# A change to a kernel

A Trainium2 kernel in Tile. Each change is traced through the code before it is run; then its result is given, and at the end why.

## The inputs

From the reference program:

~~~python
D_MODEL = 1024
BATCH = 1
SEQ = 256
DEPTH = 1
PLE_DIM = 256
EPS = 1e-6
GLA_HEADS = 4
GLA_DK = 64
GLA_DV = 128
GLA_LOWRANK = 16
GLA_TAU = 16.0
GLA_CHUNK = 64
DIFF_HEADS = 4
DIFF_DH = 64
DIFF_DV = 2 * DIFF_DH
ROPE_THETA = 500000.0
ROPE_DIM = DIFF_DH // 4
Q_BLOCK = 128
N_GROUPS = 4
EXPERTS_PER_GROUP = 8
N_EXPERTS = N_GROUPS * EXPERTS_PER_GROUP
TOP_K = 2
D_EXPERT = 256
SPLIT_SIZES = (
    GLA_HEADS * GLA_DK,
    GLA_HEADS * GLA_DK,
    GLA_HEADS * GLA_DV,
    GLA_HEADS * GLA_DV,
    GLA_LOWRANK,
    DIFF_HEADS * 2 * DIFF_DH,
    DIFF_HEADS * 2 * DIFF_DH,
    DIFF_HEADS * DIFF_DV,
    D_MODEL,
    D_MODEL,
)
D_IN = sum(SPLIT_SIZES)
kernel_name = "hybrid_gla_diffattn_hmoe_block"
~~~

The reference program's inputs, by name, type and shape:

~~~text
x: float32 [1, 256, 1024]
p: float32 [1, 1, 256, 256]
positions: int32 [1, 256]
attn_norm: float32 [1, 1024]
w_in: float32 [1, 1024, 5136]
w_a2: float32 [1, 16, 256]
b_a: float32 [1, 256]
gla_norm: float32 [1, 128]
lambda_q1: float32 [1, 64]
lambda_k1: float32 [1, 64]
lambda_q2: float32 [1, 64]
lambda_k2: float32 [1, 64]
diff_subln: float32 [1, 128]
w_branch_a: float32 [1, 512, 1024]
w_branch_b: float32 [1, 512, 1024]
w_out: float32 [1, 1024, 1024]
ffn_norm: float32 [1, 1024]
w_router_group: float32 [1, 1024, 4]
b_router_group: float32 [1, 4]
w_router_expert: float32 [1, 1024, 32]
b_router_expert: float32 [1, 32]
w_gate: float32 [1, 32, 1024, 256]
w_up: float32 [1, 32, 1024, 256]
w_down: float32 [1, 32, 256, 1024]
w_ple: float32 [1, 256, 1024]
ple_norm: float32 [1, 1024]
w_ple_gate: float32 [1, 1024, 1024]
final_norm: float32 [1024]
~~~

## The kernel

This version passes the check below. Parts that the changes do not touch are left out, as marked.

~~~python
from contextlib import ExitStack
import numpy as np
import concourse.bass as bass
import concourse.tile as tile
from concourse import mybir
from concourse.masks import make_identity
from concourse._compat import with_exitstack
F32 = mybir.dt.float32
F32R = mybir.dt.float32r
BF16 = mybir.dt.bfloat16
I32 = mybir.dt.int32
U32 = mybir.dt.uint32
AF = mybir.ActivationFunctionType
ALU = mybir.AluOpType
AX = mybir.AxisListType
PSUM = bass.MemoryType.PSUM
P = 128
T = 256
NT = T // P
D = 1024
KC = D // P
EPS = 1e-6
LAMBDA_INIT = 0.2
NEG = -3.0e38
NE = 32
CAP = 32
NQ = NE // 4
FE = 256
NSLOT = 22
NFREE = NSLOT - 11
ROWS = 4
EVERY = 3
W1, W2 = 4, 3
SG = 54
LG0, LG1, LG2 = 1, 1, 1
LATE = 2
WARM = 1, 2, 2, 2
LAG = 7
DUM1, DUM2, DUM3 = 2, 3, 0
C_GQK, C_GV, C_GR, C_AL = 0, 512, 1024, 1536
C_DQ, C_DK, C_DV, C_GA, C_GB = 1552, 2064, 2576, 3088, 4112
class Ordered:
    def __init__(self, tc, engine):
        self.tc, self.engine, self.on = tc, engine, True
    def __getattr__(self, name):
        def call(*args, **kwargs):
            ins = getattr(self.engine, name)(*args, **kwargs)
            return self.tc.keep_in_program_order(ins) if self.on else ins
        return call
@with_exitstack
def kernel_body(
    ctx, tc, x, p, positions, attn_norm, w_in, w_a2, b_a, gla_norm,
    lambda_q1, lambda_k1, lambda_q2, lambda_k2, diff_subln,
    w_branch_a, w_branch_b, w_out, ffn_norm, w_router_group, b_router_group,
    w_router_expert, b_router_expert, w_gate, w_up, w_down, w_ple, ple_norm,
    w_ple_gate, final_norm, out,
):
    nc = tc.nc
    w_in, w_a2, w_branch_a, w_branch_b, w_out = w_in[0], w_a2[0], w_branch_a[0], w_branch_b[0], w_out[0]
    w_gate, w_up, w_down, w_ple, w_ple_gate = w_gate[0], w_up[0], w_down[0], w_ple[0], w_ple_gate[0]
    xs, outs = x[0], out[0]
    cst = ctx.enter_context(tc.tile_pool(name="cst", bufs=1))
    slots = ctx.enter_context(tc.tile_pool(name="slots", bufs=1))
    psa = ctx.enter_context(tc.tile_pool(name="psa", bufs=4, space=PSUM))
    psb = ctx.enter_context(tc.tile_pool(name="psb", bufs=4, space=PSUM))
    stage, ext = ExitStack(), []
    wst = stage.enter_context(tc.tile_pool(name="wst", bufs=3))
    def slot(k, shape, dtype, name):
        return (ext[0] if k == NSLOT else slots).tile([P] + shape, dtype, tag=f"S{k}", name=name)
    def acc_bank(name):
        return psa.tile([P, 512], F32, tag="pa", name=name)
    def bank(name):
        return psb.tile([P, 512], F32, tag="pb", name=name)
    V, A, E, Y, Q = (Ordered(tc, e) for e in (nc.vector, nc.scalar, nc.tensor, nc.sync, nc.gpsimd))
    def col(t, a):
        return a[:, t:t + 1]
    xh = cst.tile([P, NT, D], F32, name="xh")
    tmp = slot(9, [2048], F32, "tmp")
    early = slot(6, [2048], F32, "early")
    xsq, g_attn, invf = early[:, 0:D], early[:, 1024:1032], early[:, 1032:1040]
    ang, rnd, tmpa = [early[:, 1080 + 16 * i:1096 + 16 * i].rearrange("p (t j) -> p t j", t=NT) for i in range(3)]
    posT, lsum = early[:, 1072:1074], early[:, 1074:1076]
    av, vecs = tmp[0:KC, 1664:1792], tmp[0:10, 1536:1664]
    posi, posf = tmp[0:NT, 1280:1408].bitcast(I32), tmp[0:NT, 1408:1536]
    wa2, alT = tmp[:, 1024:1280], tmp[:, 1792:2048]
    babc = tmp[:, 0:256]
    lams = tmp[:, 256:512].rearrange("p (i n) -> p i n", i=4)
    rts = tmp[:, 512:1024].rearrange("p (i h n) -> p i h n", i=4, h=16)
    def load_x(t, n):
        Y.dma_start(xh[:, t, n * 512:(n + 1) * 512], xs[t * P:(t + 1) * P, n * 512:(n + 1) * 512])
    load_x(0, 0)
    Y.dma_start(av, attn_norm[0].rearrange("(k p) -> k p", p=P))
    load_x(1, 0)
    Q.dma_start(posi, positions[0].rearrange("(t p) -> t p", p=P))
    wr = cst.tile([P, KC, 40], F32, name="wr")
    brt = cst.tile([P, 40], F32, name="brt")
    warm = cst.tile([P, 1], F32, name="warm")
    V.memset(warm, 0.0)
    A.activation(warm, warm, AF.Sin)
# ... lines 100 to 103 left out
    ident = cst.tile([P, P], F32, name="ident")
    make_identity(nc, ident)
    halfpi = cst.tile([P, 1], F32, name="halfpi")
    Q.memset(halfpi, float(np.float32(np.pi / 2)))
    for j in range(8):
        Q.memset(invf[:, j:j + 1], float(np.float32(500000.0 ** (-j / 8.0))))
    msk = slot(10, [4, P], F32, "msk")
    tri, tru, gmask = msk[:, 0, :], msk[:, 1, :], msk[:, 2:4, :]
    Q.memset(tri, 1.0 / 16.0)
    Q.affine_select(tri, tri, pattern=[[1, P]], compare_op=ALU.is_ge, fill=0.0, base=0, channel_multiplier=-1)
    Q.memset(tri[0:64, 64:128], 0.0)
    Q.memset(tru, 1.0 / 16.0)
    Q.affine_select(tru, tru, pattern=[[-1, P]], compare_op=ALU.is_gt, fill=0.0, base=0, channel_multiplier=1)
    Q.memset(tru[64:128, 0:64], 0.0)
    ind = cst.tile([P, 2], F32, name="ind")
# ... lines 119 to 122 left out
    Q.affine_select(gmask, gmask, pattern=[[0, 2], [1, P]], compare_op=ALU.is_ge, fill=0.0, base=0, channel_multiplier=-1)
    Q.memset(gmask[0:64, :, 64:128], 0.0)
    cmask = cst.tile([P, P], F32, name="cmask")
    Q.memset(cmask, 0.0)
    Q.affine_select(cmask, cmask, pattern=[[-1, P]], compare_op=ALU.is_ge, fill=NEG, base=0, channel_multiplier=1)
# ... lines 128 to 130 left out
    iota = cst.tile([P, NE], F32, name="iota")
    Q.iota(iota, pattern=[[1, NE]], base=0, channel_multiplier=0, allow_small_or_imprecise_dtypes=True)
    def rsqrt_steps(y, ss, scale):
        n = y.shape[-1]
        v = cst.tile([P, 8], F32, tag="rs_v", name="rs_v", bufs=2)[:, 0:n]
        a = cst.tile([P, 8], F32, tag="rs_a", name="rs_a", bufs=2)[:, 0:n]
        V.tensor_scalar(v, ss, scale, EPS, ALU.mult, ALU.add)
        yi = y.bitcast(I32)
        V.tensor_scalar(yi, v.bitcast(I32), 1, None, ALU.logical_shift_right)
        V.tensor_scalar(yi, yi, -1.0, float(0x5F3759DF), ALU.mult, ALU.add)
        V.tensor_scalar(v, v, -0.5, None, ALU.mult)
        for _ in range(3):
            yield 1
            if n == 1:
                V.scalar_tensor_tensor(a, y, v, y, ALU.mult, ALU.mult)
            else:
                V.tensor_tensor(a, y, y, ALU.mult)
                V.tensor_tensor(a, a, v, ALU.mult)
            V.scalar_tensor_tensor(y, a, 1.5, y, ALU.add, ALU.mult)
    def rsqrt(ss, n, scale, name):
        y = cst.tile([P, n], F32, tag=f"rs_{name}", name=f"{name}_y")
        for _ in rsqrt_steps(y, ss, scale):
            pass
        return y
    ring = list(range(11, NSLOT)) + [2, 5, 3, 6, 8, 7, 4, 9, 10, 1, 0, NSLOT]
    ring2 = ring[:15] + ring[19:-1]
    tiles = []
    for q in range(NQ):
        tiles += [("gu", q, i) for i in range(8)] + [("d", q, j) for j in range(4) if q < NQ - LATE]
# ... lines 160 to 162 left out
    order = iter(range(len(tiles)))
    def slot_of(i):
        return ring[i] if i < len(ring) else ring2[(i - len(ring)) % len(ring2)]
    halves = []
# ... lines 167 to 191 left out
    def split(hi, lo, src, gain):
        if gain is None:
            return (A.activation(hi, src, AF.Copy),
                    V.tensor_tensor(lo, src, hi.bitcast(F32), ALU.subtract))
        return (A.activation(hi, src, AF.Copy, scale=gain),
                V.scalar_tensor_tensor(lo, src, gain, hi.bitcast(F32), ALU.mult, ALU.subtract))
    xT = [slot(i, [KC, T], F32R, f"xT{i}") for i in range(2)]
    sinT = cst.tile([P, NT, 8], F32, name="sinT")
    cosT = cst.tile([P, NT, 8], F32, name="cosT")
    def wait(n):
        for _ in range(n):
            yield 1
    def small_loads():
        yield from wait(6)
        for dst, src in ((g_exp.rearrange("p (h r) -> p h r", r=ROWS), ffn_norm[0].rearrange("(h p r) -> p h r", p=P, r=ROWS)), (babc, b_a.to_broadcast([P, 256])), (vecs[0:8, :], ffn_norm[0].rearrange("(k p) -> k p", p=P)), (vecs[8:9, :], gla_norm), (vecs[9:10, :], diff_subln),
                         *((lams[:, j, :], l.to_broadcast([P, 64])) for j, l in enumerate((lambda_q1, lambda_k1, lambda_q2, lambda_k2)))):
            yield 1
            Y.dma_start(dst, src)
    def rope_steps():
# ... lines 211 to 213 left out
        pp = bank("pp")
        E.transpose(pp[:, 0:2], posf, ident[0:NT, 0:NT])
        V.tensor_copy(posT, pp[:, 0:2])
        for t in range(NT):
            Q.tensor_scalar(ang[:, t, :], invf, posT[:, t:t + 1], None, ALU.mult)
        MAGIC = 12582912.0
        Q.tensor_scalar(rnd, ang, float(np.float32(1.0 / (2 * np.pi))), MAGIC, ALU.mult, ALU.add)
        Q.tensor_scalar(rnd, rnd, MAGIC, None, ALU.subtract)
        c1 = 201.0 / 32.0
        c2 = 253.0 / 131072.0
        c3 = float(np.float32(2 * np.pi - c1 - c2))
        for c in (c1, c2, c3):
            Q.tensor_scalar(tmpa, rnd, -c, None, ALU.mult)
            Q.tensor_tensor(ang, ang, tmpa, ALU.add)
        Q.tensor_scalar(ang, ang, 3.1415925, -3.1415925, ALU.min, ALU.max)
        yield from wait(W2)
        A.activation(sinT, ang, AF.Sin)
        A.activation(ang, ang, AF.Abs)
        A.activation(cosT, ang, AF.Sin, scale=-1.0, bias=halfpi)
        yield 1
    pv = bank("pv")
    E.transpose(pv[:, 0:8], av, ident[0:8, 0:8])
    V.tensor_copy(g_attn, pv[:, 0:8])
    xps = {}
    def x_transposed(q):
        for t in range(NT):
            xps[q, t] = bank(f"pxT{t}{q}")
            for j in range(4):
                E.transpose(xps[q, t][:, j * P:(j + 1) * P], xh[:, t, (4 * q + j) * P:(4 * q + j + 1) * P], ident)
    def x_parts(k, ts=range(NT)):
        q, j = k // 4, k % 4
        if (q, 0) not in xps:
            x_transposed(q)
        for t in ts:
            split(xT[0][:, k, t * P:(t + 1) * P], xT[1][:, k, t * P:(t + 1) * P], xps[q, t][:, j * P:(j + 1) * P], g_attn[:, k:k + 1])
    scr = cst.tile([P, P], BF16, name="scr")
    ssx = cst.tile([P, NT], F32, name="ssx")
    rstd = []
    ready = []
    def until(what):
        while what not in ready:
            yield 1
    def x_norm():
        yield from wait(4)
        for t in range(NT):
            yield 1
            A.activation(xsq, xh[:, t, :], AF.Square, accum_out=ssx[:, t:t + 1])
        rstd.append(cst.tile([P, NT], F32, name="rstd"))
        yield 1
        yield from rsqrt_steps(rstd[0], ssx, 1.0 / D)
        yield 1
        A.activation(gqk[0], gqk_acc[0], AF.Copy, scale=col(0, rstd[0]))
        V.tensor_scalar(gqk[1], gqk_acc[1], col(1, rstd[0]), None, ALU.mult)
        ready.append("rstd")
    units, raws, parts, fill = [], {}, {}, list(range(NFREE))
    back, side = lanes = [[], []]
    def raw_load(i):
        if i < len(units) and i not in raws and i not in parts and i >= state["i"]:
            src, kc, n, name = units[i][0]
            raws[i] = wst.tile([P, kc, n], F32, tag="w_raw", name=f"{name}_r", bufs=4)
            Y.dma_start(raws[i], src.rearrange("(k p) n -> p k n", p=P))
    def part(i):
        if i < len(units) and i not in parts:
            src, kc, n, name = units[i][0]
            if i == 0:
                x_parts(0, [0])
            elif i < KC:
                x_parts(i)
            if units[i][3]:
                parts[i] = [wst.tile([P, kc, n], F32R, tag=f"w_{c}", name=f"{name}_{c}") for c in "hl"]
# ... lines 284 to 288 left out
    def step(n=1, lane=0):
        for _ in range(n):
            gens = lanes[lane]
            while gens:
                try:
                    waits[lane] = next(gens[0]) or 2
                    break
                except StopIteration:
                    gens.pop(0)
    def both(*gens):
        gens = list(gens)
        while gens:
            for g in list(gens):
                try:
                    next(g)
                except StopIteration:
                    gens.remove(g)
            yield 1
    def run(upto):
        while state["i"] < upto:
            i = state["i"]
            for a in range(5):
                raw_load(i + a)
                if a < 3:
                    part(i + a)
            units[i][1](parts.pop(i))
            state["i"] = i + 1
            part(i + 3)
            raw_load(i + 5)
            if units[i][2]:
                units[i][2]()
            for lane in range(2):
                waits[lane] -= 1
                if waits[lane] <= 0:
                    waits[lane] = 2
                    step(lane=lane)
            if i >= KC and i % EVERY == EVERY - 1:
                if fill and not halves:
                    fill.pop()
                    refill(whole=False)
                if halves:
                    Y.dma_start(*halves.pop(0))
    state = {"i": 0}
    waits = [2, 2]
    def mm3(acc, a, b, first, last):
        E.matmul(acc, a[0], b[0], start=first, stop=False)
        E.matmul(acc, a[1], b[0], start=False, stop=False)
        E.matmul(acc, a[0], b[1], start=False, stop=last)
    def stream(aT, nk, w, c0, name, done, mk=acc_bank):
        acc = []
        def emit(k):
            def f(ws):
                if k == 0:
                    acc.extend(mk(f"{name}_{t}") for t in range(NT))
                for t in range(NT):
                    mm3(acc[t], [a[:, k, t * P:(t + 1) * P] for a in aT], [w_[:, 0, :] for w_ in ws], k == 0, k == nk - 1)
            return f
        for k in range(nk):
            units.append(((w[k * P:(k + 1) * P, c0:c0 + 512], 1, 512, f"{name}_{k}"), emit(k),
                          (lambda: done(acc)) if k == nk - 1 else None, True))
    def proj(c0, dst, name, then=None):
        def done(acc):
            for t in range(NT):
                A.activation(dst[t], acc[t], AF.Copy, scale=col(t, rstd[0]))
            if then is not None:
                back.append(then())
        stream(xT, KC, w_in, c0, name, done)
    gq = slot(2, [4, 512], F32, "gq")
    gqk, gv = [gq[:, t, :] for t in range(NT)], [gq[:, 2 + t, :] for t in range(NT)]
    glc = slot(5, [2048], F32, "glc")
    xl = glc[:, 0:512].rearrange("p (t n) -> p t n", t=NT)
    la = glc[:, 512:1024].rearrange("p (t n) -> p t n", t=NT)
    eb = glc[:, 1024:1792].rearrange("p (i n) -> p i n", i=3)
    ke = glc[:, 1792:2048]
    gqk_acc = []
    stream(xT, KC, w_in, C_GQK, "gqk", gqk_acc.extend)
    for i in range(2):
        raw_load(i)
    for t in range(NT):
        load_x(t, 1)
    gains = cst.tile([P, 10], F32, name="gains")
    g_ffn, g_gla = gains[:, 0:8], gains[:, 8:9]
    g_exp = cst.tile([P, KC], F32, name="g_exp")
    g_diff = cst.tile([P, 1], F32, name="g_diff")
    nlam = cst.tile([P, 1], F32, name="nlam")
    def small_steps():
        pv = bank("pv2")
        E.transpose(pv[:, 0:10], vecs, ident[0:10, 0:10])
        V.tensor_copy(gains, pv[:, 0:10])
        V.tensor_scalar(g_diff, gains[:, 9:10], 1.0 - LAMBDA_INIT, None, ALU.mult)
        V.tensor_tensor(lams[:, 0::2, :], lams[:, 0::2, :], lams[:, 1::2, :], ALU.mult)
        V.tensor_reduce(lsum, lams[:, 0::2, :], AX.X, ALU.add)
        yield 1
        A.activation(lsum, lsum, AF.Exp)
        V.tensor_tensor(nlam, lsum[:, 1:2], lsum[:, 0:1], ALU.subtract)
        V.tensor_scalar(nlam, nlam, LAMBDA_INIT, None, ALU.subtract)
        yield 1
# ... lines 386 to 388 left out
    def forget(k0):
        def f(ws):
            if k0 == 0:
                pal.append(bank("pal"))
            for c in range(2):
                for k in range(4):
                    E.matmul(pal[0][32 * k:32 * k + 32, 0:T], ws[:, k, 0:32], xT[c][:, k0 + k, :].bitcast(F32),
                             start=k0 == c == 0, stop=k0 > 0 and c == 1)
            if k0:
                V.tensor_copy(alT, pal[0][:, 0:T])
        return f
    def log_gate():
        yield from until("rstd")
        for t in range(NT):
            pl = bank(f"pl{t}")
            E.matmul(pl[:, 0:256], alT[:, t * P:(t + 1) * P], wa2, start=True, stop=True)
            V.scalar_tensor_tensor(xl[:, t, :], pl[:, 0:256], col(t, rstd[0]), babc, ALU.mult, ALU.add)
        V.scalar_tensor_tensor(la, xl, -1.0, xl, ALU.mult, ALU.max)
        A.add_instruction(mybir.InstLoadActFuncSet(name=nc.get_next_instruction_name(), act_func_set_id=6))
        yield LG0
        A.activation(la, la, AF.Exp, scale=-1.0)
        yield LG1
        A.activation(la, la, AF.Ln, bias=1.0)
# ... lines 412 to 423 left out
    decT = cst.tile([P, 2, 2 * NT], F32, name="decT")
# ... lines 425 to 428 left out
    ssa = cst.tile([P, NT, 4], F32, name="ssa")
# ... lines 430 to 483 left out
            def intra(h, c=None):
                r = slice(0, P) if c is None else slice(64 * c, 64 * c + 64)
                E.matmul(po[r, h * P:(h + 1) * P], attT[t][:, h, r], gv[t][:, h * P:(h + 1) * P], start=h == 0,
                                 stop=h == 3 and c not in cs)
# ... lines 488 to 505 left out
    ssb = cst.tile([P, NT, 4], F32, name="ssb")
# ... lines 507 to 520 left out
    def diff_steps():
# ... lines 522 to 533 left out
        mx = cst.tile([P, NT, 8], F32, name="mx")
        sm = cst.tile([P, NT, 8], F32, name="sm")
# ... lines 536 to 556 left out
        def exps(t):
            for hc in range(8):
                A.activation(ss[t][:, hc, :], ss[t][:, hc, :], AF.Exp, scale=0.125, bias=mx[:, t, hc:hc + 1], accum_out=sm[:, t, hc:hc + 1])
                if hc % 2:
                    yield 1
        def weights(t):
            s = ss[t]
            V.reciprocal(sm[:, t], sm[:, t])
            V.tensor_scalar(sm[:, t, 4:8], sm[:, t, 4:8], nlam, None, ALU.mult)
            for h in range(4):
                V.tensor_scalar(s[:, 4 + h, :], s[:, 4 + h, :], sm[:, t, 4 + h:5 + h], None, ALU.mult)
                V.scalar_tensor_tensor(s[:, h, :], s[:, h, :], sm[:, t, h:h + 1], s[:, 4 + h, :], ALU.mult, ALU.add)
                yield 1
# ... lines 570 to 602 left out
    def gate_r(acc):
        for t in range(NT):
            A.activation(sr[t], acc[t], AF.Copy, scale=col(t, rstd[0]))
        back.append(head_steps(1))
    def gate_r_steps():
        sgr.append(slot(7, [NT, 512], F32, "sgr"))
        for t in range(NT):
            yield 1
            A.activation(sgr[0][:, t, :], sr[t], AF.Sigmoid)
    def gate_ab(b, n):
        def done(acc):
            if b == n == 0:
                side.append(gate_r_steps())
                side.append(head_steps(0))
            for t in range(NT):
                A.activation(sg[t][:, b, n * 512:(n + 1) * 512], acc[t], AF.Sigmoid, scale=col(t, rstd[0]))
        return done
    oTs, sgr = {}, []
    def head_steps(b):
        o, ss = ((oa, ssa), (ob, ssb))[b]
        r = cst.tile([P, 4 * NT], F32, name=f"ro{b}")
        yield from rsqrt_steps(r, ss.rearrange("p t h -> p (t h)"), 1.0 / P)
        for t in range(NT):
            (Q, V)[b].tensor_tensor(o[t], o[t], r[:, 4 * t:4 * t + 4].unsqueeze(2).to_broadcast([P, 4, P]), ALU.mult)
            if b == 0:
                Q.tensor_tensor(o[t], o[t], sr[t].rearrange("p (h v) -> p h v", h=4), ALU.mult)
                Q.tensor_tensor(o[t], o[t], sgr[0][:, t, :].rearrange("p (h v) -> p h v", h=4), ALU.mult)
            yield 1
        if b == 0:
            yield 5
        oT = slot((7, 4)[b], [2, 4, T], F32R, f"oT{b}")
        oTs[b] = oT
        for t in range(NT):
            pt = bank(f"poT{t}{b}")
            for h in range(4):
                E.transpose(pt[:, h * P:(h + 1) * P], o[t][:, h, :], ident)
            sl = [oT[:, i, :, t * P:(t + 1) * P] for i in range(2)]
            split(sl[0], sl[1], pt.rearrange("p (h t) -> p h t", h=4), (g_gla, g_diff)[b])
            yield 2 - b
    stream(xT, KC, w_in, C_GR, "gr", gate_r)
    for n in range(2):
        for b in range(2):
            stream(xT, KC, w_in, (C_GA, C_GB)[b] + n * 512, f"sg{b}{n}", gate_ab(b, n))
    run(SG)
    A.activation(warm, warm, AF.Sigmoid)
    run(len(units) - 12)
    Q.memset(wr[:, :, 4:8], 0.0)
    Q.memset(brt[:, 4:8], NEG)
    Y.dma_start(wr[:, :, 0:4], w_router_group[0].rearrange("(k p) g -> p k g", p=P))
    Y.dma_start(wr[:, :, 8:40], w_router_expert[0].rearrange("(k p) g -> p k g", p=P))
    Q.tensor_tensor(wr, wr, g_ffn.unsqueeze(2).to_broadcast([P, KC, 40]), ALU.mult)
    Y.dma_start(brt[:, 0:4], b_router_group.to_broadcast([P, 4]))
    Y.dma_start(brt[:, 8:40], b_router_expert.to_broadcast([P, NE]))
    run(len(units) - 4)
    for lane in (1, 0):
        while lanes[lane]:
            step(lane=lane)
    fill.extend(range(2))
    mT = []
    def branch(b, n):
        def done(acc):
            for t in range(NT):
                sl = sg[t][:, b, n * 512:(n + 1) * 512]
                V.tensor_tensor(sl, acc[t], sl, ALU.mult)
            if b == 1:
                back.append(merge_steps(n))
        return done
    def merge_steps(n):
        if n == 0:
            mT.extend(slot(i, [KC, T], F32R, f"mT{i}") for i in range(2))
        for t in range(NT):
            sl = sg[t][:, 0, n * 512:(n + 1) * 512]
            V.tensor_tensor(sl, sl, sg[t][:, 1, n * 512:(n + 1) * 512], ALU.add)
        yield 3
        for t in range(NT):
            pt = bank(f"pmT{t}{n}")
            for j in range(4):
                k = 4 * n + j
                E.transpose(pt[:, j * P:(j + 1) * P], sg[t][:, 0, k * P:(k + 1) * P], ident)
            sl = [mT[i][:, 4 * n:4 * n + 4, t * P:(t + 1) * P] for i in range(2)]
            split(sl[0], sl[1], pt.rearrange("p (k t) -> p k t", k=4), None)
            yield
        if n == 1:
            fill.extend(range(2))
    for n in range(2):
        for b, w in enumerate((w_branch_a, w_branch_b)):
            stream([oTs[b][:, i] for i in range(2)], 4, w, n * 512, f"y{b}{n}", branch(b, n), (acc_bank, bank)[n * b])
    accw = []
    def out_unit(k, n):
        def f(ws):
            if k == 0 and n == 0:
                accw.extend([acc_bank(f"wo{m}_{t}") for m in range(2)] for t in range(NT))
            if k == KC - 1 and n == 0:
                accw.append(ws)
                return
            ms = [(n, ws)] if k < KC - 1 else [(0, accw.pop()), (1, ws)]
            for t in range(NT):
                for m, w in ms:
                    mm3(accw[t][m], [a[:, k, t * P:(t + 1) * P] for a in mT], [w_[:, 0, :] for w_ in w], k == 0, k == KC - 1)
        return f
    for k in range(KC):
        for n in range(2):
            units.append(((w_out[k * P:(k + 1) * P, n * 512:(n + 1) * 512], 1, 512, f"wo{n}_{k}"), out_unit(k, n),
                          (lambda: fill.extend(range(2))) if (k, n) == (1, 1) else None, True))
    run(len(units))
    while back:
        step()
    ss2 = cst.tile([P, NT, 2], F32, name="ss2")
    ph1 = {}
    def h1_half(t, n):
        sl = xh[:, t, n * 512:(n + 1) * 512]
        V.tensor_tensor(sl, accw[t][n], sl, ALU.add)
        ph1[t, n] = bank(f"ph1T{t}{n}")
        for j in range(4):
            k = 4 * n + j
            E.transpose(ph1[t, n][:, j * P:(j + 1) * P], xh[:, t, k * P:(k + 1) * P], ident)
    def h1_square(t, n):
        A.activation(accw[t][n], xh[:, t, n * 512:(n + 1) * 512], AF.Square, scale=1.0 / 32, accum_out=ss2[:, t, n:n + 1])
    for t in range(NT):
        for n in range(2):
            h1_half(t, n)
# ... lines 724 to 726 left out
    ext.append(ctx.enter_context(tc.tile_pool(name="ext", bufs=1)))
    refill(3 + len(fill))
    del fill[:]
    Y.on = False
    wk = ctx.enter_context(tc.tile_pool(name="wk", bufs=1))
    misc = wk.tile([P, D], F32, name="misc")
    hTb, pwb, hsb = misc[:, 0:512].rearrange("p (a s) -> p a s", a=4), misc[:, 512:768], misc[:, 768:1024]
    wrf = wr.rearrange("p k n -> p (k n)")
    late_s = []
    def xg_tile(name):
        return wk.tile([P, KC, P], F32, tag="xg", name=name)
    def ys_tile(q):
        if q < 2:
            return wk.tile([P, D], F32, tag="xg", name=f"ys{q}")
        if not late_s:
            late_s.append(slot(NSLOT, [4, 512], F32, "late"))
        return late_s[0][:, 0:2, :].rearrange("p a b -> p (a b)")
    onesb = wk.tile([P, P], BF16, name="onesb")
    Q.memset(onesb, 1.0)
    trib = scr
    Q.affine_select(trib, onesb, pattern=[[1, P]], compare_op=ALU.is_ge, fill=0.0, base=0, channel_multiplier=-1)
    def transposed(dst, t, name):
        for q in range(2):
            pt = bank(f"{name}{t}{q}")
            for j in range(4):
                k = 4 * q + j
                E.transpose(pt[:, j * P:(j + 1) * P], xh[:, t, k * P:(k + 1) * P], ident)
            V.tensor_tensor(dst[:, 4 * q:4 * q + 4, :], pt.rearrange("p (k t) -> p k t", k=4),
                                    g_ffn[:, 4 * q:4 * q + 4].unsqueeze(2).to_broadcast([P, 4, P]), ALU.mult)
    lg = wk.tile([P, NT, 40], F32, name="lg")
    Mb = wk.tile([P, NT, NE], BF16, name="Mb")
    comb = wrf[:, 0:64].rearrange("p (t e) -> p t e", t=NT)
    rk = wk.tile([P, NT, NE], F32, name="rk")
    h1T = [xg_tile("h1T0"), misc.rearrange("p (k s) -> p k s", k=KC)]
    prs = [acc_bank(f"pr{t}") for t in range(NT)]
    rstd2 = wk.tile([P, NT], F32, name="rstd2")
    mhalf = wk.tile([P, 1], F32, name="mhalf")
    Q.memset(mhalf, -0.5)
    def inv_root(y, ms):
        V.scalar_tensor_tensor(y, ms[0], EPS, ms[1], ALU.add, ALU.add)
        Q.tensor_tensor(y, y, mhalf, ALU.pow)
    for t in range(NT):
# ... lines 769 to 774 left out
        inv_root(col(t, rstd2), (ss2[:, t, 0:1], ss2[:, t, 1:2]))
        for k in range(KC):
            E.matmul(prs[t][:, 0:40], h1T[t][:, k, :], wr[:, k, :], start=k == 0, stop=k == KC - 1)
    def sm(shape, name, dt=F32):
        return wk.tile([P] + shape, dt, name=f"r_{name}")
# ... lines 780 to 782 left out
    pk = bank("pk")
    dfs, pqs, pgs = {}, {}, {}
    def one_hot(q, t):
        if q not in dfs:
            dfs[q] = wk.tile([P, NT, 4, CAP], BF16, tag="df", name=f"df{q}")
            pqs[q] = wk.tile([P, NT, 4 * CAP], F32, tag="pq", name=f"pq{q}")
        df = dfs[q][:, t]
        yield V.tensor_tensor(df, rk[:, t, 4 * q:4 * q + 4].unsqueeze(2).to_broadcast([P, 4, CAP]),
                              iota[:, 0:CAP].unsqueeze(1).to_broadcast([P, 4, CAP]), ALU.subtract)
        yield V.tensor_scalar(pqs[q][:, t, :], df.rearrange("p e s -> p (e s)"), 1.0, col(t, rstd2), ALU.is_equal, ALU.mult)
    def gather(q, t):
        if q not in pgs:
            pgs[q] = [bank(f"pxg{q}{kk}") for kk in range(2)]
        for kk in range(2):
            for j in range(4):
                E.matmul(pgs[q][kk][:, j * P:(j + 1) * P], xh[:, t, kk * 512 + j:(kk + 1) * 512:ROWS], pqs[q][:, t, :],
                         start=t == 0 and j == 0, stop=t == NT - 1 and j == 3)
                yield 1
    def route(t):
        yield V.scalar_tensor_tensor(lg[:, t, :], prs[t][:, 0:40], col(t, rstd2), brt, ALU.mult, ALU.add)
        yield V.max(g8[:, t, :], lg[:, t, 0:8])
        yield V.max_index(gi8[:, t, :], g8[:, t, :], lg[:, t, 0:8])
        yield V.tensor_tensor(pen[:, t, :], iota[:, 0:4], gi8[:, t, 0:1].to_broadcast([P, 4]), ALU.not_equal)
        yield V.scalar_tensor_tensor(em[:, t, :].rearrange("p (g j) -> p g j", g=4), pen[:, t, :].unsqueeze(2).to_broadcast([P, 4, 8]),
                                     NEG, lg[:, t, 8:40].rearrange("p (g j) -> p g j", g=4), ALU.mult, ALU.add)
        yield V.max(e8[:, t, :], em[:, t, :])
        yield V.max_index(ei8[:, t, :], e8[:, t, :], em[:, t, :])
        yield V.tensor_tensor(oh[:, t], iota.unsqueeze(1).to_broadcast([P, 2, NE]), ei8[:, t, 0:2].unsqueeze(2).to_broadcast([P, 2, NE]),
                              ALU.is_equal)
        yield V.tensor_tensor(Mb[:, t, :], oh[:, t, 0, :], oh[:, t, 1, :], ALU.add)
        sl = pk[:, t * NE:(t + 1) * NE]
        for u in range(t):
            E.matmul(sl, onesb, Mb[:, u, :], start=u == 0, stop=False)
        E.matmul(sl, trib, Mb[:, t, :], start=t == 0, stop=True)
        ready.append(f"pk{t}")
        keep_warm((DUM2, DUM3)[t])
        yield V.tensor_tensor(rk[:, t, :], sl, Mb[:, t, :], ALU.mult)
        yield from one_hot(0, t)
        for i, _ in enumerate(gather(0, t)):
            if i:
                yield from until("pk1")
    def keep_warm(n):
        idle = bank("idle") if n else None
        for _ in range(n):
            E.matmul(idle[:, 0:P], ident, ident, start=True, stop=True)
    keep_warm(DUM1)
    routes = [route(t) for t in range(NT)]
# ... lines 830 to 835 left out
    def late():
# ... lines 837 to 840 left out
        for t in range(NT):
            A.activation(gex, lg[:, t, 0:8], AF.Exp, bias=ngm[:, t, :], accum_out=gp[:, t:t + 1])
            A.activation(pe[:, t, :], e8[:, t, 0:2], AF.Exp, bias=nem[:, t, :], accum_out=pw[:, t:t + 1])
        V.tensor_tensor(pw, pw, gp, ALU.mult)
        V.reciprocal(pw, pw)
        V.tensor_tensor(pe, pe, pw.unsqueeze(2).to_broadcast([P, NT, 2]), ALU.mult)
        V.tensor_tensor(oh, oh, pe.unsqueeze(3).to_broadcast([P, NT, 2, NE]), ALU.mult)
        V.tensor_tensor(comb, oh[:, :, 0, :], oh[:, :, 1, :], ALU.add)
    def counts():
        pc = bank("pc")
        for t in range(NT):
            E.matmul(pc[:, 0:NE], onesb, Mb[:, t, :], start=t == 0, stop=t == NT - 1)
        cmax = wk.tile([P, 1], F32, name="cmax")
        over = wk.tile([P, 1], I32, name="over")
        V.tensor_reduce(cmax, pc[:, 0:NE], AX.X, ALU.max)
        V.tensor_scalar(over, cmax, CAP + 0.5, None, ALU.is_gt)
        return over
    def overflow():
        flag = nc.values_load(counts()[0:1, 0:1], min_val=0, max_val=1)
        with tc.If(flag > 0):
# ... lines 861 to 863 left out
            for t in range(NT):
                transposed(hx[t], t, "ov_x")
            pb4 = [bank(f"ov_p{i}") for i in range(4)]
            wt2 = late_s[0][:, 0, :]
            hT, hh = hTb.rearrange("p (f t) s -> p f (t s)", f=2), hsb
            with tc.For_i(0, NE, 1) as e:
                for k in range(KC):
                    for c, w in enumerate((w_gate, w_up)):
                        Q.dma_start(wt2[:, c * FE:(c + 1) * FE],
                                          w[bass.ds(e, 1), k * P:(k + 1) * P, :].rearrange("e p f -> p (e f)"))
                    for t in range(NT):
                        E.matmul(pb4[t], hx[t][:, k, :], wt2, start=k == 0, stop=k == KC - 1)
                for t in range(NT):
                    A.activation(hh, pb4[t][:, 0:FE], AF.Silu, scale=col(t, rstd2))
                    V.scalar_tensor_tensor(hh, pb4[t][:, FE:], col(t, rstd2), hh, ALU.mult, ALU.mult)
                    V.tensor_scalar(hh, hh, cw[:, t, bass.ds(e, 1)], None, ALU.mult)
                    pt = pb4[2 + t]
                    for f in range(2):
                        E.transpose(pt[:, f * P:(f + 1) * P], hh[:, f * P:(f + 1) * P], ident)
                    V.tensor_copy(hT[:, :, t * P:(t + 1) * P], pt[:, 0:256].rearrange("p (f t) -> p f t", f=2))
                for n in range(2):
                    for f in range(2):
                        Q.dma_start(wt2, w_down[bass.ds(e, 1), f * P:(f + 1) * P, n * 512:(n + 1) * 512]
                                          .rearrange("e p f -> p (e f)"))
                        for t in range(NT):
                            E.matmul(yp[t][n], hT[:, f, t * P:(t + 1) * P], wt2, start=False, stop=False)
    kept = []
    def ple_steps():
        pin_s, rows = slot(ring[15], [4, 512], F32, "pin"), slot(ring[16], [2, D], F32, "rows")
        pin = pin_s[:, 0, :].rearrange("p (t n) -> p t n", t=NT)
        pT = pin_s[:, 1, :].rearrange("p (k t) -> p k t", k=2)
        wpl, ple = slot(ring[17], [2, D], F32, "wpl"), slot(ring[18], [NT, D], F32, "ple")
        Y.dma_start(pin, p[0, 0].rearrange("(t p) n -> p t n", p=P))
        norms = [pin_s[32 * i:32 * i + 1, 2:4, :] for i in range(2)]
        Y.dma_start(norms[0].rearrange("p a b -> p (a b)"), ple_norm)
        Y.dma_start(norms[1].rearrange("p a b -> p (a b)"), final_norm.unsqueeze(0))
        Y.dma_start(wpl, w_ple.rearrange("(k p) n -> p k n", p=P))
        one = cmask[0:64, :]
        Q.memset(one, 1.0)
        yield
        pt = bank("ppT")
        for t in range(NT):
            for k in range(2):
                E.transpose(pt[:, k * T + t * P:k * T + (t + 1) * P], pin[:, t, k * P:(k + 1) * P], ident)
        V.tensor_copy(pT.rearrange("p k t -> p (k t)"), pt)
        yield
        for i in range(2):
# ... lines 911 to 915 left out
        sse = wk.tile([P, NT, 2], F32, name="sse")
# ... lines 917 to 929 left out
    yp = []
# ... lines 931 to 941 left out
        for kk in range(0, KC, 4):
# ... lines 943 to 954 left out
            wts = [wtiles.pop(("gu", q, 4 * h + j)) for j in range(4)]
# ... lines 956 to 964 left out
        hs = hsb
# ... lines 966 to 968 left out
        pt = bank(f"phT{q}")
# ... lines 970 to 996 left out
    for q in range(NQ - LATE):
        experts_in(q)
        hT = hTs[q]
        py = [bank(f"py{q}{n}") for n in range(2)]
# ... lines 1001 to 1011 left out
        if q == 0:
            yp.extend([acc_bank(f"y{t}{n}") for n in range(2)] for t in range(NT))
        for t in range(NT):
            for n in range(2):
                E.matmul(yp[t][n], hT[:, 2 + t, :], ys[:, n * 512:(n + 1) * 512], start=q == 0, stop=q == NQ - LATE - 1)
        if q == 2:
            overflow()
# ... lines 1019 to 1021 left out
    while back:
        step()
    rows, ple = kept
    one1 = wk.tile([P, 1], F32, name="one1")
    Q.memset(one1, 1.0)
    last_h, last_o = misc[:, 0:512], slot(NSLOT, [2 * LATE, P], F32R, "oT_last")
    for c in range(LATE):
        q = NQ - LATE + c
        hTs[q] = last_h[:, c * 256:(c + 1) * 256].rearrange("p (a s) -> p a s", a=2)
        oTs_[q] = last_o[:, 2 * c:2 * c + 2, :]
        wsl[q] = wk.tile([P, 1], F32, name=f"wsl{q}")
    for q in range(NQ - LATE, NQ):
        experts_in(q)
    for t in range(NT):
        for n in range(2):
            sl = xh[:, t, n * 512:(n + 1) * 512]
            V.tensor_tensor(sl, yp[t][n], sl, ALU.add)
    V.on = A.on = E.on = Q.on = True
    h2T = [slot((ring[15], ring[17])[c], [KC, T], F32R, f"h2T{c}") for c in range(2)]
    first = tiles.index(("gu", NQ - 1, 6))
    ysb = wk.tile([P, 2, 2, 256], F32R, tag="xg", name="ys_last")
    pg, wgs = {}, {}
    def outs_of(c, i):
        return [ysb[:, (LATE * i + c) % 2, j, :] for j in range(2)]
    def down(c, i):
        q = NQ - LATE + c
        wt, py = wtiles.pop(("dq", q, i)), bank(f"pyq{c}{i}")
        for f in range(2):
            for e in range(4):
                E.matmul(py[32 * e:32 * e + 32, 0:256], hTs[q][:, f, 32 * e:32 * e + 32], wt[:, 2 * e + f, :],
                         start=f == 0, stop=f == 1)
        split(*outs_of(c, i), py[:, 0:256], None)
    def scatter(c, i):
        if c == 0:
            pzs[i] = bank(f"pz{i}")
        for t in range(NT):
            for j, y in enumerate(outs_of(c, i)):
                E.matmul(pzs[i][:, t * 256:(t + 1) * 256], oTs_[NQ - LATE + c][:, t, :], y,
                         start=c == t == j == 0, stop=c == LATE - 1 and t == j == 1)
        if c == LATE - 1:
            sl = xh[:, :, i * 256:(i + 1) * 256]
            V.tensor_tensor(sl, pzs[i].rearrange("p (t n) -> p t n", t=NT), sl, ALU.add)
    def wg_parts(i):
        raw = wtiles.pop(("wg", 0, i))
        wgs[i] = [slot(slot_of(first + 2 * i + c), [2, D], F32R, f"wg{i}{c}") for c in range(2)]
        for k in range(2):
            A.activation(wgs[i][0][:, k, :], raw[:, k, :], AF.Copy)
        return [lambda k=k: V.tensor_tensor(wgs[i][1][:, k, :], raw[:, k, :], wgs[i][0][:, k, :].bitcast(F32), ALU.subtract)
                for k in range(2)]
    def turn(i):
        pt = bank(f"ph2T{i}")
        for j in range(2):
            for t in range(NT):
                E.transpose(pt[:, j * T + t * P:j * T + (t + 1) * P], xh[:, t, (2 * i + j) * P:(2 * i + j + 1) * P], ident)
        los = wg_parts(i)
        los[0]()
        split(*[h[:, 2 * i:2 * i + 2, :].rearrange("p k t -> p (k t)") for h in h2T], pt, None)
        los[1]()
    def gate(i, k, c, t, n):
        if (t, n) not in pg:
            pg[t, n] = acc_bank(f"pg{t}{n}")
        E.matmul(pg[t, n], h2T[c == 1][:, 2 * i + k, t * P:(t + 1) * P], wgs[i][c == 2][:, k, n * 512:(n + 1) * 512],
                 start=i == k == c == 0, stop=i == 3 and k == 1 and c == 2)
    pzs = {}
# ... lines 1086 to 1090 left out
    for i in range(3):
# ... lines 1092 to 1094 left out
        for count, then in order:
            for _ in range(count):
                gate(*g.pop(0))
            if then:
                then()
    sgs = slot(slot_of(first + 9), [NT, D], F32, "sgs")
    sso = [[wk.tile([P, 1], F32, name=f"sso{t}{j}") for j in range(2 + t)] for t in range(NT)]
    ro = [wk.tile([P, 1], F32, name=f"ro_{t}") for t in range(NT)]
    pieces = [(0, 0, 512, 0), (0, 512, 1024, 1), (1, 0, 512, 0), (1, 512, 768, 1), (1, 768, 1024, 2)]
    def sig(p_):
        t, a, b, j = p_
        A.activation(sgs[:, t, a:b], pg[t, a // 512][:, a % 512:a % 512 + b - a], AF.Sigmoid)
    def mul(p_, engine=V):
        t, a, b, j = p_
        engine.tensor_tensor(sgs[:, t, a:b], sgs[:, t, a:b], ple[:, t, a:b], ALU.mult)
    def add(p_):
        t, a, b, j = p_
        V.tensor_tensor(xh[:, t, a:b], xh[:, t, a:b], sgs[:, t, a:b], ALU.add)
    def square(p_):
        t, a, b, j = p_
        A.activation(pg[t, a // 512][:, a % 512:a % 512 + b - a], xh[:, t, a:b], AF.Square, scale=1.0 / 32, accum_out=sso[t][j])
    def square_v(p_):
        t, a, b, j = p_
        V.scalar_tensor_tensor(pg[0, 0][:, 0:b - a], xh[:, t, a:b], 1.0 / D, xh[:, t, a:b], ALU.mult, ALU.mult,
                               accum_out=sso[t][j])
    def normed(t, n, engine=Q):
        cs = slice(n * 512, (n + 1) * 512)
        engine.tensor_tensor(sgs[:, t, cs], xh[:, t, cs], rows[:, 1, cs], ALU.mult)
    def scaled(t, a, b):
        sl = sgs[:, t, a:b]
        A.activation(sl, sl, AF.Copy, scale=ro[t])
        Y.dma_start(outs[t * P:(t + 1) * P, a:b], sl)
    def finished(t, a, b):
        sl = xh[:, t, a:b]
        V.scalar_tensor_tensor(sl, sl, ro[t], rows[:, 1, a:b], ALU.mult, ALU.mult)
        Y.dma_start(outs[t * P:(t + 1) * P, a:b], sl)
    def root(t):
        if t:
            V.tensor_tensor(sso[t][0], sso[t][0], sso[t][1], ALU.add)
        inv_root(ro[t], (sso[t][0], sso[t][-1]))
    for banks in (((0, 0), (0, 1)), ((1, 0),), ((1, 1),)):
        for c in range(3):
            for t, n in banks:
                for k in range(2):
                    gate(3, k, c, t, n)
    b00, b01, b10, h0, h1 = pieces
    for f, *a in ((sig, b00), (mul, b00), (sig, b01), (mul, b01, Q), (add, b00), (sig, b10), (square, b00), (mul, b10), (normed, 0, 0),
                  (add, b01), (sig, h0), (sig, h1), (square, b01), (add, b10), (mul, h0), (root, 0), (mul, h1), (normed, 0, 1),
                  (add, h0), (square, b10), (add, h1), (scaled, 0, 0, 512), (square, h0), (square_v, h1), (root, 1), (normed, 1, 0, V),
                  (scaled, 0, 512, 1024), (scaled, 1, 0, 512), (finished, 1, 512, 768), (finished, 1, 768, 1024)):
        f(*a)
_INS = ['x', 'p', 'positions', 'attn_norm', 'w_in', 'w_a2', 'b_a', 'gla_norm', 'lambda_q1', 'lambda_k1',
        'lambda_q2', 'lambda_k2', 'diff_subln', 'w_branch_a', 'w_branch_b', 'w_out', 'ffn_norm',
        'w_router_group', 'b_router_group', 'w_router_expert', 'b_router_expert', 'w_gate', 'w_up', 'w_down',
        'w_ple', 'ple_norm', 'w_ple_gate', 'final_norm']
_OUTS = [((1, 256, 1024), 'float32')]
def kernel(**inputs):
# ... lines 1152 to 1158 left out
    for name in _INS:
        a = _np.ascontiguousarray(inputs[name])
        arrays[f"in_{name}_dram"] = a
        args.append(nc.dram_tensor(f"in_{name}_dram", a.shape, _mybir.dt.from_np(a.dtype), kind="ExternalInput").ap())
    for i, (shape, dtype) in enumerate(_OUTS):
        dt = _mybir.dt.from_np(_np.dtype(dtype))
        args.append(nc.dram_tensor(f"out_{i}_dram", shape, dt, kind="ExternalOutput").ap())
# ... lines 1166 to 1171 left out
~~~

## The check

Each version is built for the chip and then run in the instruction-level simulator with its race detector on. The run must end, and the outputs must be finite and agree with the reference within bounds. A version can fail by a data race, a semaphore race, a deadlock, NaN or inf, wrong values, a read of memory that it has not written, or a refusal by the build. The simulator fills memory that was never written with NaN and refuses most reads of bytes that still belong to an earlier tile. Tile gives a tile its slot at its first write; tiles of one tag take their slots in the order in which the code first writes them, while other ready work may be reordered; a deadlock over slots is found when the kernel is built.

## Change 1, to the kernel above

~~~diff
--- before.py
+++ after.py
@@ -67,6 +67,10 @@
     wst = stage.enter_context(tc.tile_pool(name="wst", bufs=3))
     def slot(k, shape, dtype, name):
         return (ext[0] if k == NSLOT else slots).tile([P] + shape, dtype, tag=f"S{k}", name=name)
+    def by_rows(a):
+        return a.rearrange("q (p r) -> q p r", r=ROWS)
+    def by_runs(a):
+        return a.rearrange("q (r p) -> q p r", r=ROWS)
     def acc_bank(name):
         return psa.tile([P, 512], F32, tag="pa", name=name)
     def bank(name):
@@ -75,6 +79,7 @@
     def col(t, a):
         return a[:, t:t + 1]
     xh = cst.tile([P, NT, D], F32, name="xh")
+    xn = slot(NSLOT - 1, [NT, D], F32, "xn")
     tmp = slot(9, [2048], F32, "tmp")
     early = slot(6, [2048], F32, "early")
     xsq, g_attn, invf = early[:, 0:D], early[:, 1024:1032], early[:, 1032:1040]
@@ -87,7 +92,7 @@
     lams = tmp[:, 256:512].rearrange("p (i n) -> p i n", i=4)
     rts = tmp[:, 512:1024].rearrange("p (i h n) -> p i h n", i=4, h=16)
     def load_x(t, n):
-        Y.dma_start(xh[:, t, n * 512:(n + 1) * 512], xs[t * P:(t + 1) * P, n * 512:(n + 1) * 512])
+        Y.dma_start(xn[:, t, n * 512:(n + 1) * 512], xs[t * P:(t + 1) * P, n * 512:(n + 1) * 512])
     load_x(0, 0)
     Y.dma_start(av, attn_norm[0].rearrange("(k p) -> k p", p=P))
     load_x(1, 0)
@@ -239,7 +244,7 @@
         for t in range(NT):
             xps[q, t] = bank(f"pxT{t}{q}")
             for j in range(4):
-                E.transpose(xps[q, t][:, j * P:(j + 1) * P], xh[:, t, (4 * q + j) * P:(4 * q + j + 1) * P], ident)
+                E.transpose(xps[q, t][:, j * P:(j + 1) * P], xn[:, t, (4 * q + j) * P:(4 * q + j + 1) * P], ident)
     def x_parts(k, ts=range(NT)):
         q, j = k // 4, k % 4
         if (q, 0) not in xps:
@@ -257,7 +262,7 @@
         yield from wait(4)
         for t in range(NT):
             yield 1
-            A.activation(xsq, xh[:, t, :], AF.Square, accum_out=ssx[:, t:t + 1])
+            A.activation(xsq, xn[:, t, :], AF.Square, accum_out=ssx[:, t:t + 1])
         rstd.append(cst.tile([P, NT], F32, name="rstd"))
         yield 1
         yield from rsqrt_steps(rstd[0], ssx, 1.0 / D)
@@ -366,6 +371,10 @@
         raw_load(i)
     for t in range(NT):
         load_x(t, 1)
+    for n in range(2):
+        for t in range(NT):
+            cs = slice(n * 512, (n + 1) * 512)
+            Q.tensor_copy(by_runs(xh[:, t, cs]), by_rows(xn[:, t, cs]))
     gains = cst.tile([P, 10], F32, name="gains")
     g_ffn, g_gla = gains[:, 0:8], gains[:, 8:9]
     g_exp = cst.tile([P, KC], F32, name="g_exp")
@@ -648,9 +657,11 @@
     run(len(units) - 12)
     Q.memset(wr[:, :, 4:8], 0.0)
     Q.memset(brt[:, 4:8], NEG)
-    Y.dma_start(wr[:, :, 0:4], w_router_group[0].rearrange("(k p) g -> p k g", p=P))
-    Y.dma_start(wr[:, :, 8:40], w_router_expert[0].rearrange("(k p) g -> p k g", p=P))
-    Q.tensor_tensor(wr, wr, g_ffn.unsqueeze(2).to_broadcast([P, KC, 40]), ALU.mult)
+    for h in range(2):
+        hs = slice(h * 512, (h + 1) * 512)
+        Y.dma_start(wr[:, 4 * h:4 * h + 4, 0:4], w_router_group[0][hs, :].rearrange("(p r) g -> p r g", r=ROWS))
+        Y.dma_start(wr[:, 4 * h:4 * h + 4, 8:40], w_router_expert[0][hs, :].rearrange("(p r) g -> p r g", r=ROWS))
+    Q.tensor_tensor(wr, wr, g_exp.unsqueeze(2).to_broadcast([P, KC, 40]), ALU.mult)
     Y.dma_start(brt[:, 0:4], b_router_group.to_broadcast([P, 4]))
     Y.dma_start(brt[:, 8:40], b_router_expert.to_broadcast([P, NE]))
     run(len(units) - 4)
@@ -710,8 +721,8 @@
     ss2 = cst.tile([P, NT, 2], F32, name="ss2")
     ph1 = {}
     def h1_half(t, n):
-        sl = xh[:, t, n * 512:(n + 1) * 512]
-        V.tensor_tensor(sl, accw[t][n], sl, ALU.add)
+        sl = by_runs(xh[:, t, n * 512:(n + 1) * 512])
+        V.tensor_tensor(sl, by_rows(accw[t][n]), sl, ALU.add)
         ph1[t, n] = bank(f"ph1T{t}{n}")
         for j in range(4):
             k = 4 * n + j
@@ -752,7 +763,7 @@
                 k = 4 * q + j
                 E.transpose(pt[:, j * P:(j + 1) * P], xh[:, t, k * P:(k + 1) * P], ident)
             V.tensor_tensor(dst[:, 4 * q:4 * q + 4, :], pt.rearrange("p (k t) -> p k t", k=4),
-                                    g_ffn[:, 4 * q:4 * q + 4].unsqueeze(2).to_broadcast([P, 4, P]), ALU.mult)
+                                    g_exp[:, 4 * q:4 * q + 4].unsqueeze(2).to_broadcast([P, 4, P]), ALU.mult)
     lg = wk.tile([P, NT, 40], F32, name="lg")
     Mb = wk.tile([P, NT, NE], BF16, name="Mb")
     comb = wrf[:, 0:64].rearrange("p (t e) -> p t e", t=NT)
@@ -795,7 +806,8 @@
             pgs[q] = [bank(f"pxg{q}{kk}") for kk in range(2)]
         for kk in range(2):
             for j in range(4):
-                E.matmul(pgs[q][kk][:, j * P:(j + 1) * P], xh[:, t, kk * 512 + j:(kk + 1) * 512:ROWS], pqs[q][:, t, :],
+                k = 4 * kk + j
+                E.matmul(pgs[q][kk][:, j * P:(j + 1) * P], xh[:, t, k * P:(k + 1) * P], pqs[q][:, t, :],
                          start=t == 0 and j == 0, stop=t == NT - 1 and j == 3)
                 yield 1
     def route(t):
@@ -870,7 +882,7 @@
                 for k in range(KC):
                     for c, w in enumerate((w_gate, w_up)):
                         Q.dma_start(wt2[:, c * FE:(c + 1) * FE],
-                                          w[bass.ds(e, 1), k * P:(k + 1) * P, :].rearrange("e p f -> p (e f)"))
+                                          w[bass.ds(e, 1), k // 4 * 512 + k % 4:(k // 4 + 1) * 512:ROWS, :].rearrange("e p f -> p (e f)"))
                     for t in range(NT):
                         E.matmul(pb4[t], hx[t][:, k, :], wt2, start=k == 0, stop=k == KC - 1)
                 for t in range(NT):
@@ -1032,13 +1044,14 @@
         wsl[q] = wk.tile([P, 1], F32, name=f"wsl{q}")
     for q in range(NQ - LATE, NQ):
         experts_in(q)
+    first = tiles.index(("gu", NQ - 1, 6))
+    hn = slot(slot_of(first - 4), [NT, D], F32, "hn")
     for t in range(NT):
         for n in range(2):
-            sl = xh[:, t, n * 512:(n + 1) * 512]
-            V.tensor_tensor(sl, yp[t][n], sl, ALU.add)
+            cs = slice(n * 512, (n + 1) * 512)
+            V.tensor_tensor(by_rows(hn[:, t, cs]), by_rows(yp[t][n]), by_runs(xh[:, t, cs]), ALU.add)
     V.on = A.on = E.on = Q.on = True
     h2T = [slot((ring[15], ring[17])[c], [KC, T], F32R, f"h2T{c}") for c in range(2)]
-    first = tiles.index(("gu", NQ - 1, 6))
     ysb = wk.tile([P, 2, 2, 256], F32R, tag="xg", name="ys_last")
     pg, wgs = {}, {}
     def outs_of(c, i):
@@ -1059,7 +1072,7 @@
                 E.matmul(pzs[i][:, t * 256:(t + 1) * 256], oTs_[NQ - LATE + c][:, t, :], y,
                          start=c == t == j == 0, stop=c == LATE - 1 and t == j == 1)
         if c == LATE - 1:
-            sl = xh[:, :, i * 256:(i + 1) * 256]
+            sl = hn[:, :, i * 256:(i + 1) * 256]
             V.tensor_tensor(sl, pzs[i].rearrange("p (t n) -> p t n", t=NT), sl, ALU.add)
     def wg_parts(i):
         raw = wtiles.pop(("wg", 0, i))
@@ -1072,7 +1085,7 @@
         pt = bank(f"ph2T{i}")
         for j in range(2):
             for t in range(NT):
-                E.transpose(pt[:, j * T + t * P:j * T + (t + 1) * P], xh[:, t, (2 * i + j) * P:(2 * i + j + 1) * P], ident)
+                E.transpose(pt[:, j * T + t * P:j * T + (t + 1) * P], hn[:, t, (2 * i + j) * P:(2 * i + j + 1) * P], ident)
         los = wg_parts(i)
         los[0]()
         split(*[h[:, 2 * i:2 * i + 2, :].rearrange("p k t -> p (k t)") for h in h2T], pt, None)
@@ -1109,23 +1122,23 @@
         engine.tensor_tensor(sgs[:, t, a:b], sgs[:, t, a:b], ple[:, t, a:b], ALU.mult)
     def add(p_):
         t, a, b, j = p_
-        V.tensor_tensor(xh[:, t, a:b], xh[:, t, a:b], sgs[:, t, a:b], ALU.add)
+        V.tensor_tensor(hn[:, t, a:b], hn[:, t, a:b], sgs[:, t, a:b], ALU.add)
     def square(p_):
         t, a, b, j = p_
-        A.activation(pg[t, a // 512][:, a % 512:a % 512 + b - a], xh[:, t, a:b], AF.Square, scale=1.0 / 32, accum_out=sso[t][j])
+        A.activation(pg[t, a // 512][:, a % 512:a % 512 + b - a], hn[:, t, a:b], AF.Square, scale=1.0 / 32, accum_out=sso[t][j])
     def square_v(p_):
         t, a, b, j = p_
-        V.scalar_tensor_tensor(pg[0, 0][:, 0:b - a], xh[:, t, a:b], 1.0 / D, xh[:, t, a:b], ALU.mult, ALU.mult,
+        V.scalar_tensor_tensor(pg[0, 0][:, 0:b - a], hn[:, t, a:b], 1.0 / D, hn[:, t, a:b], ALU.mult, ALU.mult,
                                accum_out=sso[t][j])
     def normed(t, n, engine=Q):
         cs = slice(n * 512, (n + 1) * 512)
-        engine.tensor_tensor(sgs[:, t, cs], xh[:, t, cs], rows[:, 1, cs], ALU.mult)
+        engine.tensor_tensor(sgs[:, t, cs], hn[:, t, cs], rows[:, 1, cs], ALU.mult)
     def scaled(t, a, b):
         sl = sgs[:, t, a:b]
         A.activation(sl, sl, AF.Copy, scale=ro[t])
         Y.dma_start(outs[t * P:(t + 1) * P, a:b], sl)
     def finished(t, a, b):
-        sl = xh[:, t, a:b]
+        sl = hn[:, t, a:b]
         V.scalar_tensor_tensor(sl, sl, ro[t], rows[:, 1, a:b], ALU.mult, ALU.mult)
         Y.dma_start(outs[t * P:(t + 1) * P, a:b], sl)
     def root(t):
~~~

### Trace

1. The diff by hunk.
- Adds helpers `by_rows` ("q (p r) -> q p r") and `by_runs` ("q (r p) -> q p r"), r=4.
- Adds `xn`, tag S21, [P,2,1024] F32. `load_x`, the x transposes and the Square of `x_norm` move from `xh` to `xn`.
- Adds four `Q.tensor_copy` from `xn` to `xh`, permuted within each 512-column half.
- Router weights load as "(p r) g -> p r g" per half, and `wr` is multiplied by `g_exp` instead of `g_ffn`.
- `h1_half` adds `by_rows(accw)` into `by_runs(xh)`.
- `transposed` uses `g_exp`; `gather` reads contiguous blocks of `xh`; the overflow weight DMA takes rows with step 4.
- `first` moves up. `hn` takes the tag of `slot_of(first - 4)` and receives yp + xh in natural order.
- `scatter`, `turn`, `add`, `square`, `square_v`, `normed` and `finished` use `hn`.

2. The permutation. `by_rows` element (p,r) is column 4p+r, and `by_runs` element (p,r) is column 128r+p. The copy therefore gives xh[h*512+128r+p] = x[h*512+4p+r]. For p=0, r=1: xh[128] = x[1]. For p=127, r=3: xh[511] = x[511]. All 512 destinations are covered once, so no column of `xh` stays NaN. Both views have shape [128,128,4] and step partitions only in dim 0, which the SBUF page of the Trainium skill requires.

3. Gather. The old operand was `xh[:, t, kk*512+j : (kk+1)*512 : ROWS]`, features kk*512+4p+j. The new one is block k=4kk+j, which holds the same features: kk=0, j=0 gives 4p; kk=1, j=3 gives 512+4p+3. The gathered tile has the same layout as before, so the expert weights loaded by the partly hidden `refill` still match it.

4. Router. `g_exp` is loaded from "(h p r) -> p h r", so g_exp[p,4h+r] = ffn_norm[h*512+4p+r]. The new `wr[:, 4h+r, :]` row p is router row h*512+4p+r. Three layouts (the xh block, `wr`, `g_exp`) agree. The DMA shapes are [128,4,4] and [128,4,32] on both sides, with a contiguous last dim. Is `h1T` scaled by a gain that now disagrees? Its lines are left out. The gain is already folded into `wr`, and `ph1` is a transpose of `xh` in blocks k, so nothing printed calls for a second gain.

5. Is `g_exp` written before the new read on `Q`? `small_loads` issues it first, then `babc`, then `vecs`. The old read of `g_ffn` at the same place needed `small_steps`, whose `E.transpose(pv[:, 0:10], vecs, ...)` follows the `vecs` load of that same generator. The `g_exp` DMA is thus recorded before the multiply, and Tile adds the semaphore.

6. Life of `xn` on S21. It fits a slot: 2*1024*4 = 8192 bytes, equal to the [2048] F32 and [4,512] tiles. Who else uses S21? `ring[10]` is 21, so the eleventh weight tile goes there. The earliest possible trigger for it, at one tile per three units from i=8, is i=38, and `halves` only delays that. Readers of `xn`: the four Q copies are recorded before any `run`; transposes of q=0 come at part(0), those of q=1 at part(4). The `x_norm` Squares come after wait(4) on a lane, and they feed `rstd`. `gqk_acc` is scaled by it and its accumulators must be freed for later streams. All reads precede the refill in program order, so the new tile waits for a release that does not depend on it. No cycle forms here. Where `x_norm` is appended is left out.

7. The Q copies. `Q` keeps program order, so later Pool work waits on the second-half loads. Those run on `Y` behind two raw loads whose buffers (bufs=4) are fresh; none needs Pool, which closes the hang question. Operands are SBUF on both sides, legal for GpSimd. Each core reads and writes its own partitions, so the Pool core warning does not apply between these copies.

8. `h1_half`. The add reads PSUM in natural order plus one SBUF input and writes in place with the identical pattern, so every element is read at its own write position. acc[4p+r] meets xh[128r+p], the same feature. Only one operand is from PSUM, which the PSUM page allows. The sum in `h1_square` is invariant under the permutation within a half.

9. Overflow branch. For k=0 the rows are 0,4,...,508; for k=5 they are 513,...,1021; for k=7 they are 515,...,1023. Each gives 128 rows and none passes 1024. They match hx block k, scaled by `g_exp[:, k]`. The e axis has size 1, so "(e f)" still merges.

10. The slot of `hn`. Could it collide with a live tile? `ring` has 23 entries and `ring2` 15+3 = 18. With 12 tiles per q for q<6 and 8 for q=6, `first` is 72+8+6 = 86 if the left-out lines add only after the loop. slot_of(82) = ring2[59%18=5] = S16, last held by ("gu",7,2). The visible later keys are "dq" (8) and "wg" (4), giving indices 88 to 99, whose positions run from 11 around to 4. Position 5 would be index 100. If some of those twelve sit before `first`, fewer follow it, and the period of 18 still keeps first-4 unvisited.
Other late tenants: h2T on S8 and S4, rows S7, ple S9, the split wg tiles on 20,21,2,5,3,6,10,1, sgs on S11, last_o on S22. None is S16.

11. Release of that slot. `hn` is first written after both `experts_in` calls, which consume all of gu(7,*). Its write waits on matmuls recorded earlier, and no printed earlier work waits on `hn`. No cycle.

12. Contents of `hn`. hn[4p+r] = yp[4p+r] + xh[128r+p], natural order, for all four (t,n), before any `scatter` or `turn`. The scatter adds 256 natural columns, matching the natural down-weight output. The final helpers all use `hn`, `ple` and `rows` in natural order. A missed `xh` reader would give wrong values: the printed tail has none, and the hidden lines of the `order` list cannot be checked.

13. New outer names `cs`, `hs`, `h`. `experts_in` assigns its own `hs`, and `normed` its own `cs`. `intra` reads `cs`, which the outer scope never bound before, so the hidden part of gla_steps must bind it locally. Rebinding `first` earlier is harmless, since `tiles` is complete.

14. Weighing. No printed line leads to a fault. The riskiest new access is the write of `hn` into a ring slot: a weight tile refilled there but read later could stop the build. It is closed by `ring2` having 18 entries against at most 12 visible tile keys after ("gu",7,7). Next is `xn` on S21, closed by its reads coming before the eleventh refill. The forecast is that the version passes, with the hidden readers of `xh` as the remaining doubt.

Verdict before the run: it passes the check (chance of passing: 88 in 100).

### Result

The version passed the check. It also gave the right result on a Trainium2 chip.

## Why change 1 passed

A near version deadlocked:

~~~text
DeadlockException: Deadlock detected!
Tile hn_3419 (needed by I-3420, InstTensorTensor from kernel.py::47) is waiting for a slot of tag 'S14' of pool 'slots' (bufs=1); all of that tag's slots are held by wt98_3380.
If the tiles on a line above must be live at the same time, raise bufs= for their tag or give some of them another tag.
  line 1179, in kernel: with _tile.TileContext(nc) as tc:
~~~

From that version to this one:

~~~diff
--- before.py
+++ after.py
@@ -1046,5 +1046,5 @@
         experts_in(q)
     first = tiles.index(("gu", NQ - 1, 6))
-    hn = slot(slot_of(first - 6), [NT, D], F32, "hn")
+    hn = slot(slot_of(first - 4), [NT, D], F32, "hn")
     for t in range(NT):
         for n in range(2):
~~~

The tightest place is `hn = slot(slot_of(first - 4), [NT, D], F32, "hn")`, which takes a ring slot late in the kernel. In the code, `ring` has 23 entries, `ring2` has 18, and `first` is 72+8+6 = 86. So `hn` takes the slot of index 82: 82-23 = 59, 59%18 = 5, S16. Its next turn would be index 100. The visible keys ("dq" 8, "wg" 4) end the list at 99, a margin of one tile. The earlier holder, ("gu",7,2), is read in `experts_in`, before `hn` is written.

The near version used `first - 6`: index 80, 57%18 = 3, S14. Index 98 gives 75%18 = 3 as well, so `wt98` has the same tag. The message names exactly that: `hn` waits for 'S14', "held by wt98_3380". The rule is the message's: a bufs=1 tag serves one live tile. `wt98` is the "dq" tile ("dq", 7, 3), read only in `down(1, 3)`, which is called after the transposes of `hn` in `turn(0)`. Those reads are matmuls on `E`, which keeps program order there (`V.on = A.on = E.on = Q.on = True`), so they queue behind the transposes that need `hn`; that closes the circle.

The permutation also holds: `by_runs` and `by_rows` pair column 128r+p with 4p+r in the copy, `h1_half` and the `hn` add, and `g_exp`, `wr` and the overflow rows use the same order.

The trace in hindsight. The forecast was right. Step 10 decided it: 86, S16, positions 11 to 4 for indices 88 to 99, and index 100 as the next turn all recount correctly, and the near message's S14 and wt98 agree with `first` = 86. Step 14's "18 entries against at most 12 visible tile keys" is true but does not separate this version from the near one; the deciding count is 17 tiles after index 82 (83 to 99) against a period of 18. Steps 4, 6, 10, 12 and 13 rested partly on left-out lines (`h1T`, where `x_norm` is appended, the later keys, the `order` list, the binding of `cs`). The pass settles these doubts for this version, and the correct chip result agrees.

To carry over. When a new long-lived tile borrows a slot from a rotating ring of bufs=1 tags, compute the next index that lands on the same slot. Check, for it and for each later index on that slot, that it lies past the last tile, or that its tile is finished before the borrower's first write, or that its tile is refilled only after the borrower's last read.
